# A change to a kernel

A Trainium2 kernel in raw Bass. Each change is traced through the code before it is run; then its result is given, and at the end why.

## The inputs

From the reference program:

~~~python
D_MODEL = 2048
BATCH = 1
SEQ = 256
DEPTH = 1
DEC_BATCH = 8
DEC_SEQ = 16
PAST_LEN = 256
CHUNK = 64
SWA_WIDTH = D_MODEL // 2
GLA_WIDTH = D_MODEL - SWA_WIDTH
SWA_HEAD_DIM = 64
SWA_HEADS = SWA_WIDTH // SWA_HEAD_DIM
SWA_KV_HEADS = max(1, SWA_HEADS // 8)
SWA_GROUP = SWA_HEADS // SWA_KV_HEADS
WINDOW = 128
WINDOW_CHUNKS = WINDOW // CHUNK
BAND = (WINDOW_CHUNKS + 1) * CHUNK
GLA_HEADS = 4
GLA_DV = GLA_WIDTH // GLA_HEADS
GLA_DK = GLA_DV // 2
GLA_GATE_RANK = 16
GLA_GATE_NORM = 16.0
GLA_BLOCK = 16
N_GROUPS = 4
EXPERTS_PER_GROUP = 8
N_EXPERTS = N_GROUPS * EXPERTS_PER_GROUP
TOP_K = 2
EXPERT_HIDDEN = D_MODEL // 4
MOE_BLOCK = 128
N_MOD = 6
EPS = 1e-6
NEG_INF = -1e30
IN_SIZES = (SWA_HEADS * SWA_HEAD_DIM, SWA_KV_HEADS * SWA_HEAD_DIM, SWA_KV_HEADS * SWA_HEAD_DIM,
            GLA_HEADS * GLA_DK, GLA_HEADS * GLA_DK, GLA_HEADS * GLA_DV, GLA_HEADS * GLA_DV,
            GLA_GATE_RANK)
D_IN = sum(IN_SIZES)
~~~

The reference program's inputs, by name, type and shape:

~~~text
x_prompt: float32 [1, 256, 2048]
x_sample: float32 [8, 16, 2048]
cache_swa_k: float32 [1, 8, 128, 2, 64]
cache_swa_v: float32 [1, 8, 128, 2, 64]
state_gla: float32 [1, 8, 4, 128, 256]
c_prompt: float32 [1, 2048]
c_sample: float32 [8, 2048]
g_mix_norm: float32 [1, 2048]
g_ffn_norm: float32 [1, 2048]
w_ada: float32 [1, 2048, 12288]
b_ada: float32 [1, 12288]
w_in: float32 [1, 2048, 4368]
attn_sinks: float32 [1, 16]
w_gla_gate: float32 [1, 16, 512]
b_gla_gate: float32 [1, 512]
g_gla_norm: float32 [1, 256]
w_out: float32 [1, 2048, 2048]
w_router_group: float32 [1, 2048, 4]
b_router_group: float32 [1, 4]
w_router_expert: float32 [1, 2048, 32]
b_router_expert: float32 [1, 32]
w_expert_gate: float32 [1, 32, 2048, 512]
w_expert_up: float32 [1, 32, 2048, 512]
w_expert_down: float32 [1, 32, 512, 2048]
g_final: float32 [2048]
~~~

## The kernel

This version passes the check below. Parts that the changes do not touch are left out, as marked.

~~~python
from contextlib import ExitStack
import concourse.bass as bass
from concourse import mybir
from concourse.alu_op_type import AluOpType as ALU
ACT = mybir.ActivationFunctionType
AX = mybir.AxisListType
F32 = mybir.dt.float32
I32 = mybir.dt.int32
U32 = mybir.dt.uint32
P = 128
D = 2048
KC = D // P
NT = 3
TOK = NT * P
NMOD = 6
DEC_B, DEC_T = 8, 16
WIN, CHUNK, HD = 128, 64, 64
SWA_H, SWA_KV = 16, 2
DK, DV, GH, GB = 128, 256, 4, 16
NE, GRP, EPG = 32, 4, 8
HID = 512
W = 64
NOVER = 2 * TOK // W
QN = 512
EPS = 1e-6
BIG = 4096.0
NEG = -1e30
COL_KV, COL_QB, COL_VB, COL_AB = 1024, 1280, 2304, 4352
PRE = 8
RING = 12
U_ADA0 = 0
U_KVA = 2 * KC
U_T = U_KVA + 3
U_V = U_T + 48
U_ADA4 = U_V + 16
U_OUT = U_ADA4 + 32
U_MOE = U_OUT + 16
UE = 12
def wait_count(eng, sem, n):
    if not isinstance(n, int) or n > 0:
        eng.wait_ge(sem, n)
def peeled(eng, body, times, chain=None, per=0):
    body(0)
    if chain:
        chain.loop_from_one(per)
    with eng.Fori(1, times) as i:
        if chain:
            chain.enter(i, per)
        body(i)
        if chain:
            chain.leave(times)
class Chain:
    def __init__(self, eng, sem):
        self.eng, self.sem, self.n, self.extra, self.at = eng, sem, 0, 0, 0
    def __call__(self, ins):
        ins.then_inc(self.sem, 1)
        self.n += 1
        self.eng.wait_ge(self.sem, self.extra + self.n)
    def count(self, ins):
        ins.then_inc(self.sem, 1)
        self.n += 1
    def wait(self):
        self.eng.wait_ge(self.sem, self.extra + self.n)
    def loop_from_one(self, per):
        self.n -= per
    def enter(self, i, per):
        self.at, self.per, self.extra = self.n, per, i * per
    def leave(self, times):
        assert self.n - self.at == self.per, (self.n - self.at, self.per)
        self.n, self.extra = self.at + times * self.per, 0
def encoder_step(nc, A, O):
    with ExitStack() as ctx:
        def sb(name, shape, dt=F32):
            return ctx.enter_context(nc.sbuf_tensor(name, shape, dt))
        def sem(name):
            return ctx.enter_context(nc.semaphore(name))
        ring = sb("ring", [P, RING * D])
        xbuf = sb("xbuf", [P, NT * D])
        hbuf = sb("hbuf", [P, KC * TOK])
# ... lines 80 to 88 left out
        sinks_s = sb("sinks_s", [P, SWA_KV])
        ident = sb("ident", [P, P])
        tri_lt = sb("tri_lt", [P, P])
        ones = sb("ones", [P, P])
# ... lines 93 to 96 left out
        token = sb("token", [P, 2, NT])
        half = sb("half", [P, 1])
        stat = sb("stat", [P, 64])
        rs = sb("rs", [P, 3, 4])
        rt = low[:, 0:NT * 256].rearrange("p (t c) -> p t c", t=NT)
        gtab = sb("gtab", [P, NE + 1])
        stab = sb("stab", [P, NE])
        dest_i = sb("dest_i", [P, 2 * NT], I32)
        tok_i = sb("tok_i", [P, 2 * NT], I32)
        gate = sb("gate", [P, 2, NT])
        ov_f = hbuf[0:1, 4096:5120]
        ov_i = sb("ov_i", [1, 64], I32)
        cur = sb("cur", [P, 8, 1], I32)
        gcur, scur, ocur_i = cur[:, 0:2, :], cur[:, 2:4, :], cur[:, 4, :]
        ocur = stat[:, 56:60].unsqueeze(2)
        bank = [ctx.enter_context(nc.psum_tensor(f"bank{i}", [P, QN], F32)) for i in range(8)]
        h2_dram = nc.dram_tensor("h2_rows", (2 * TOK, D // 2), F32, kind="Internal").ap()
        y_dram = nc.dram_tensor("y_rows", (4 * TOK, D // 2), F32, kind="Internal").ap()
        slots_dram = nc.dram_tensor("slot_table", (NE * TOK + P, 1), I32, kind="Internal").ap()
        def unit(s):
            return ring[:, s * D:(s + 1) * D]
        arena = ring[:, PRE * D:RING * D]
        x = xbuf[:, :].rearrange("p (t d) -> p t d", t=NT)
        vr = xbuf[:, :].rearrange("p (a t c) -> p a t c", a=2, t=NT)
        hT = hbuf[:, :].rearrange("p (k n) -> p k n", k=KC)
        zT = zbuf[:, :].rearrange("p (k n) -> p k n", k=16)
        crow = zbuf[0:9, 0:D]
        ctmp = dbuf[:, 2560:2704].rearrange("p (k r) -> p k r", k=KC)
        bias = arena[:, 0:2048].rearrange("p (m c) -> p m c", m=4)
        mix_gain = arena[:, 3072:3584]
        ffn_gain = arena[:, 5120:5632]
        modT = arena[:, 7300:7588].rearrange("p (m k r) -> p m k r", m=2, k=KC)
        cT = dbuf[:, 2048:2560].rearrange("p (k r) -> p k r", k=KC)
        empty = arena[:, 7200:7297].bitcast(I32)
        tri_le = arena[:, 6144:6272]
        after = arena[:, 6272:6400]
        tri_gts = arena[:, 6400:6528]
        band = arena[:, 6528:6784]
        par_row = arena[:, 6784:7040].rearrange("p (u n) -> p u n", u=2)
        dec = arena[:, 7040:7136].rearrange("p (h b) -> p h b", h=GH)
        past_kT = arena[:, 0:2048].rearrange("p (b j n) -> p b j n", b=DEC_B, j=SWA_KV)
        kT2 = arena[:, 2048:2816].rearrange("p (j n) -> p j n", j=SWA_KV)
        q_s = hbuf[:, 4096:5120].rearrange("p (b j n) -> p b j n", b=DEC_B, j=SWA_KV)
# ... lines 140 to 144 left out
        PT = dbuf[:, 3072:4096].rearrange("p (u n) -> p u n", u=2)
        lg = arena[:, 0:1536].rearrange("p (t c) -> p t c", t=NT)
        E = arena[:, 1536:3584].rearrange("p (h l n) -> p h l n", h=GH, l=4)
# ... lines 148 to 150 left out
        AT = arena[:, 5632:6144]
# ... lines 152 to 159 left out
        Sin = [dbuf[:, :].rearrange("p (q c) -> p q c", q=4),
               ring[:, D:3 * D].rearrange("p (q c) -> p q c", q=4)]
        r_tmp = [arena[:, 1024 * u:1024 * u + 1024] for u in range(2)]
        kflat = kva[:, :, :].rearrange("p t c -> p (t c)")
# ... lines 164 to 177 left out
        hid = [hbuf[:, 512 + 256 * u:768 + 256 * u] for u in range(2)]
# ... lines 179 to 183 left out
        loaded = [sem(f"loaded{s}") for s in range(RING)]
        unit_used = sem("unit_used")
# ... lines 186 to 207 left out
        h2_out = [sem("h2_out0"), sem("h2_out1"), sem("h2_out2")]
        h2T_ps, h2T_sb, logit_ps = sem("h2T_ps"), sem("h2T_sb"), sem("logit_ps")
        g_arg, g_exp, rank_rdy, rank_ps, dest_rdy = sem("g_arg"), sem("g_exp"), sem("rank_rdy"), sem("rank_ps"), sem("dest_rdy")
        slots_init, slots_set, slots_in, tabs = sem("slots_init"), sem("slots_set"), sem("slots_in"), sem("tabs")
        ov_rdy, xg_zero, gfin_in = sem("ov_rdy"), sem("xg_zero"), sem("gfin_in")
        gat = [sem("gat0"), sem("gat1")]
        sct = [sem("sct0"), sem("sct1")]
        eT_ps, eT_v, eT_a = sem("eT_ps"), sem("eT_v"), sem("eT_a")
        gu_ps, gu_exp, hid_sb, hT_ps, hT_sb = sem("gu_ps"), sem("gu_exp"), sem("hid_sb"), sem("hT_ps"), sem("hT_sb")
        y_v, y_a, moe_done, y_gated = sem("y_v"), sem("y_a"), sem("moe_done"), sem("y_gated")
        yk_in = [sem("yk_in0"), sem("yk_in1"), sem("yk_in2")]
        fin_rs, fin_mul = sem("fin_rs"), sem("fin_mul")
        fin_sum, fin_sq, fin_rdy, fin_out = sem("fin_sum"), sem("fin_sq"), sem("fin_rdy"), sem("fin_out")
        rlog, rstd = sem("rlog"), sem("rstd")
        ocur_rdy = sem("ocur_rdy")
        ocur_in, router_in = sem("ocur_in"), sem("router_in")
        ch_v, ch_a, ch_p, ch_r = sem("ch_v"), sem("ch_a"), sem("ch_p"), sem("ch_r")
        w_ada, w_in, w_out = A["w_ada"][0], A["w_in"][0], A["w_out"][0]
        ada_v = w_ada.rearrange("(k p) (m c) -> p k m c", p=P, m=NMOD)
        in_v = w_in.rearrange("(k p) c -> p k c", p=P)
        out_v = w_out.rearrange("(k p) c -> p k c", p=P)
        eg_v = A["w_expert_gate"][0].rearrange("e (g p r c) f -> p e g r (c f)", g=2, r=2, c=4)
        eu_v = A["w_expert_up"][0].rearrange("e (g p r c) f -> p e g r (c f)", g=2, r=2, c=4)
        ed_v = A["w_expert_down"][0].rearrange("e (k p) d -> p e k d", p=P)
        st_v = A["state_gla"][0].rearrange("b h k v -> b k h v")
        so_v = O["gla_state_sample"][0].rearrange("b h k v -> b k h v")
        yout = [O["y_prompt"][0, 0:P, :], O["y_prompt"][0, P:2 * P, :],
                O["y_sample"].rearrange("b t d -> (b t) d")]
        y_rows = y_dram.rearrange("(k t p g) c -> t p k (g c)", k=2, t=NT, g=2)
        h2_rows = h2_dram.rearrange("(t p g) c -> t p (g c)", t=NT, g=2)
        H2_STEPS = [(q, t, q) for q in range(4) for t in range(2)] + [(4 + q, 2, q) for q in range(4)]
        LOGIT_BANK = (2, 5, 2)
        GATE_BANKS = ((7, 1, 5, 6), (0, 1, 6, 7))
        def steps_done(n):
            return 2 * n if n <= 4 else 4 + n
        GO_BANKS = (5, 6, 7, 1)
        OUTER_BANKS = (0, 2, 3, 4)
        def o_bank(t, h):
            if t == 2:
                return bank[GO_BANKS[h]][:, 0:DV]
            return bank[5 + h // 2][:, (h % 2) * DV:(h % 2 + 1) * DV]
        def loads_before(s):
            return len(range(s, U_MOE, PRE)) if s < PRE else 0
        block = ctx.enter_context(nc.Block())
        @block.sync
        def _(sp):
            sp.dma_start(crow[0:1, :], A["c_prompt"]).then_inc(c_in, 16)
            sp.dma_start(crow[1:9, :], A["c_sample"]).then_inc(c_in, 16)
            for t in range(2):
                sp.dma_start(x[:, t, :], A["x_prompt"][0, t * P:(t + 1) * P, :]).then_inc(x_in, 16)
            sp.dma_start(x[:, 2, :], A["x_sample"].rearrange("b t d -> (b t) d")).then_inc(x_in, 16)
            def fetch(n, src, dst=None, shift=0):
                if n >= PRE:
                    sp.wait_ge(unit_used, n - PRE + 1 + shift)
                dst = unit(n % PRE) if dst is None else dst
                sp.dma_start(dst, src).then_inc(loaded[n % PRE], 16)
            def quad(s):
                return unit(s).rearrange("p (k c) -> p k c", k=4)
            for m in range(2):
                for k in range(KC):
                    fetch(U_ADA0 + m * KC + k, ada_v[:, k, m, :])
            for q in range(2):
                n = U_KVA + q
                fetch(n, in_v[:, 8 * q:8 * q + 8, COL_KV:COL_KV + 256],
                      unit(n % PRE).rearrange("p (k c) -> p k c", k=8))
            n = U_KVA + 2
            fetch(n, in_v[:, :, COL_AB:COL_AB + 16], unit(n % PRE)[:, 0:256].rearrange("p (k c) -> p k c", k=KC))
            with sp.Fori(0, 2) as a:
                n = U_T
                for b in range(2):
                    for q in range(4):
                        fetch(n, in_v[:, 4 * q:4 * q + 4, bass.ds(a * COL_QB + QN * b, QN)], quad(n % PRE), 24 * a)
                        n += 1
                    for k in range(8 * b, 8 * b + 8):
                        fetch(n, ada_v[:, k, bass.ds(a + 2, 1), :].rearrange("p m c -> p (m c)"), None, 24 * a)
                        n += 1
            for i in range(4):
                for q in range(4):
                    n = U_V + 4 * i + q
                    c = COL_VB + QN * ((i + 2) % 4)
                    fetch(n, in_v[:, 4 * q:4 * q + 4, c:c + QN], quad(n % PRE))
            for m in range(2):
                for k in range(KC):
                    fetch(U_ADA4 + m * KC + k, ada_v[:, k, 4 + m, :])
            for i in range(4):
                for q in range(4):
                    n = U_OUT + 4 * i + q
                    if n == U_OUT + 6:
                        sp.wait_ge(s_st[1], 64)
                    fetch(n, out_v[:, 4 * q:4 * q + 4, QN * i:QN * i + QN], quad(n % PRE))
            def expert(e, first):
                for j in range(UE):
                    if first:
                        if j < PRE:
                            last = max(n for n in range(U_MOE) if n % PRE == j)
                            sp.wait_ge(unit_used, last + 1)
                        elif j == PRE:
                            sp.wait_ge(og_sb, NT)
                            sp.wait_ge(s_new, 6)
                            sp.wait_ge(mods, NMOD + 2)
                    else:
                        sp.wait_ge(unit_used, U_MOE + UE * (e - 1) + j + 1)
                    if j < 8:
                        src = (eg_v if j < 4 else eu_v)[:, bass.ds(e, 1), j % 4 // 2, j % 2, :].rearrange("p e f -> p (e f)")
                        dst = unit(j)
                    else:
                        src = ed_v[:, bass.ds(e, 1), j - 8, :].rearrange("p e d -> p (e d)")
                        dst = unit(j)
                    sp.dma_start(dst, src).then_inc(loaded[j], 16)
            expert(0, True)
            with sp.Fori(1, NE) as e:
                expert(e, False)
            sp.wait_ge(ov_rdy, 1)
            n_over = sp.value_load(ov_i[0:1, 0:1], min_val=0, max_val=NOVER)
            with sp.If(n_over > 0):
                with sp.Fori(0, n_over) as i:
                    e = sp.value_load(ov_i[0:1, bass.ds(i + 1, 1)], min_val=0, max_val=NE - 1)
                    for j in range(UE):
                        sp.wait_ge(unit_used, U_MOE + UE * (NE - 1) + UE * i + j + 1)
                        if j < 8:
                            src = (eg_v if j < 4 else eu_v)[:, bass.ds(e, 1), j % 4 // 2, j % 2, :].rearrange("p e f -> p (e f)")
                            dst = unit(j)
                        else:
                            src = ed_v[:, bass.ds(e, 1), j - 8, :].rearrange("p e d -> p (e d)")
                            dst = unit(j)
                        sp.dma_start(dst, src).then_inc(loaded[j], 16)
            with sp.Else():
                sp.nop()
        @block.gpsimd
        def _(pool):
            link = Chain(pool, ch_p)
            g = nc.gpsimd
            link(g.memset(ident[:, :], 0.0))
            link(g.affine_select(out=ident[:, :], in_=ident[:, :], compare_op=ALU.not_equal, fill=1.0, base=0,
                                 pattern=[[-1, P]], channel_multiplier=1))
            link(g.memset(stat[:, :], 0.0))
            g.memset(stat[:, 45:46], EPS).then_inc(ident_ready, 1)
            link(g.memset(ones[:, :], 1.0))
            def blocks(m, strict, value):
                v = m[:, :].rearrange("p (b c) -> p b c", c=GB)
                link(g.memset(m[:, :], value))
                if strict:
                    link(g.affine_select(out=v, in_=v, compare_op=ALU.is_gt, fill=0.0, base=0,
                                         pattern=[[-GB, 8], [-1, GB]], channel_multiplier=1))
                    link(g.affine_select(out=v, in_=v, compare_op=ALU.is_ge, fill=0.0, base=GB - 1,
                                         pattern=[[GB, 8], [0, GB]], channel_multiplier=-1))
                else:
                    link(g.affine_select(out=v, in_=v, compare_op=ALU.is_ge, fill=0.0, base=0,
                                         pattern=[[GB, 8], [1, GB]], channel_multiplier=-1))
# ... lines 357 to 418 left out
            def pairs(m, w):
                v = m.rearrange("p (b u c) -> p b u c", u=2, c=w)
                n, left, right = P // (2 * w), v[:, :, 0, :], v[:, :, 1, :]
                link(g.memset(m, 1.0 / 16.0))
                link(g.affine_select(out=left, in_=left, compare_op=ALU.is_gt, fill=0.0, base=0,
                                     pattern=[[-2 * w, n], [-1, w]], channel_multiplier=1))
                link(g.affine_select(out=left, in_=left, compare_op=ALU.is_ge, fill=0.0, base=w - 1,
                                     pattern=[[2 * w, n], [0, w]], channel_multiplier=-1))
                link(g.affine_select(out=right, in_=right, compare_op=ALU.is_ge, fill=0.0, base=w,
                                     pattern=[[2 * w, n], [1, w]], channel_multiplier=-1))
                link(g.affine_select(out=right, in_=right, compare_op=ALU.is_ge, fill=0.0, base=-w,
                                     pattern=[[-2 * w, n], [0, w]], channel_multiplier=1))
# ... lines 431 to 471 left out
            for t in range(NT):
                pool.wait_ge(h2_v, 8 if t < 2 else 12)
                g.dma_start(h2_rows[t], h2[t % 2]).then_inc(h2_out[t], 16)
            pool.wait_ge(slots_init, 16)
# ... lines 476 to 491 left out
            def settle(c):
                link.count(g.tensor_tensor(stat[0:1, 60 + c:61 + c], stat[0:1, 62:63], stat[0:1, 62:63], ALU.add))
            def gather(idx, u):
                settle(0)
                g.indirect_dma_start(xg[u], None, h2_dram, bass.IndirectOffsetOnAxis(idx.bitcast(U32), 0),
                                     bounds_check=rows_max, oob_is_err=False).then_inc(gat[u], 16)
            def scatter(idx, u):
                settle(1)
                g.indirect_dma_start(y_dram, bass.IndirectOffsetOnAxis(idx.bitcast(U32), 0), ysb[u], None,
                                     bounds_check=pairs_max, oob_is_err=False).then_inc(sct[u], 16)
            link(g.memset(cur[:, :, :], 0))
            def column(out, tab, c):
                link(g.tensor_copy(out, tab[:, bass.ds(c, 1)]))
            column(gcur[:, 0, :], gtab, 0)
            gather(gcur[:, 0, :], 0)
            def expert_rows(i):
                for u in range(2):
                    wait_count(pool, eT_ps, 2 * i + u)
                    column(gcur[:, 1 - u, :], gtab, 2 * i + (u + 1))
                    gather(gcur[:, 1 - u, :], 1 - u)
                    pool.wait_ge(y_v, 2 * i + (u + 1))
                    pool.wait_ge(y_a, 2 * i + (u + 1))
                    column(scur[:, u, :], stab, 2 * i + u)
                    scatter(scur[:, u, :], u)
# ... lines 516 to 522 left out
            with pool.If(n_over > 0):
                with pool.Fori(0, n_over) as i:
                    link.enter(i, 2)
                    at = pool.value_load(ov_i[0:1, bass.ds(i + 1 + NOVER, 1)], min_val=0, max_val=NE * TOK)
                    for q in range(2):
                        g.dma_start(cur[64 * q:64 * q + 64, 4, :], slots_dram[bass.ds(at, W), :]).then_inc(ocur_in, 16)
                    pool.wait_ge(ocur_rdy, i + 1)
                    gather(gcur[:, 0, :], 0)
# ... lines 531 to 549 left out
        def _(pe):
# ... lines 551 to 557 left out
            def x_T(n):
                t, q = n // 4, n % 4
                pe.wait_ge(xn, t + 1)
                if n >= 2:
                    pe.wait_ge(xT_sb, n - 1)
                for k in range(4):
                    last = tr(bank[6 + n % 2][:, k * P:(k + 1) * P], x[:, t, (4 * q + k) * P:(4 * q + k + 1) * P], ident[:, :])
                last.then_inc(xT_ps, 1)
            def landed(n, extra=0):
                pe.wait_ge(loaded[n % PRE], 16 * (n // PRE + 1) + extra)
            def ada(b, n, k, extra=0):
                landed(n, extra)
                for q in range(4):
                    last = mm(bank[b][32 * q:32 * q + 32, :], cT[:, k, :], unit(n % PRE)[:, q * QN:(q + 1) * QN],
                              start=(k == 0), stop=(k == KC - 1))
                last.then_inc(unit_used, 1)
            for m in range(2):
                for k in range(KC):
# ... lines 576 to 586 left out
            def h_chunk(k):
                pe.wait_ge(h_prompt, k + 1)
                pe.wait_ge(h_sample, 2 * (k // 4) + 2)
            for q in range(2):
# ... lines 591 to 593 left out
                for kk_ in range(8):
                    k = 8 * q + kk_
                    h_chunk(k)
                    for t in range(NT):
                        last = mm(bank[t][:, 0:256], hT[:, k, t * P:(t + 1) * P], w[:, kk_, :],
                                  start=(k == 0), stop=(k == KC - 1))
                last.then_inc(unit_used, 1)
            n = U_KVA + 2
            landed(n)
            w = unit(n % PRE)[:, 0:256].rearrange("p (k c) -> p k c", k=KC)
            for k in range(KC):
                r = 32 * (k % 4)
                last = mm(bank[3][r:r + 16, 0:TOK], w[:, k, :], hT[:, k, :], start=(k < 4), stop=(k >= KC - 4))
            last.then_inc(unit_used, 1)
            def block_T(n, extra):
                for q in range(4):
                    landed(n + q, extra)
                    w = unit((n + q) % PRE).rearrange("p (k c) -> p k c", k=4)
                    for kk_ in range(4):
                        k = 4 * q + kk_
                        for c in range(4):
                            last = mm(bank[c][:, 0:TOK], w[:, kk_, c * P:(c + 1) * P], hT[:, k, :],
                                      start=(k == 0), stop=(k == KC - 1))
                    last.then_inc(unit_used, 1)
            def block_V(n, extra):
                for q in range(4):
                    landed(n + q, extra)
                    w = unit((n + q) % PRE).rearrange("p (k c) -> p k c", k=4)
                    for kk_ in range(4):
                        k = 4 * q + kk_
                        for t in range(NT):
                            last = mm(bank[t][:, :], hT[:, k, t * P:(t + 1) * P], w[:, kk_, :],
                                      start=(k == 0), stop=(k == KC - 1))
                    last.then_inc(unit_used, 1)
            with pe.Fori(0, 2) as a:
                for b in range(2):
# ... lines 630 to 726 left out
            def gate_logits(t):
                mm(bank[5 + t][:, :], abT[:, t * P:(t + 1) * P], wgate, start=True, stop=True).then_inc(lg_ps, 1)
# ... lines 729 to 741 left out
            def suffixes(t):
                if t:
                    pe.wait_ge(s_new, t)
                    pe.wait_ge(lg_sb, NT)
                mm(bank[2][:, :], (tri_gts if t == 2 else after)[:, :], lg[:, t, :], start=True, stop=True)
                if t == 1:
                    for h in range(GH):
                        mm(bank[7][:, h * P:(h + 1) * P], lg[:, t, h * P:(h + 1) * P], until, start=True, stop=True)
                for h in range(GH):
                    last = tr(bank[3][:, h * P:(h + 1) * P], zT[:, 12 + h, t * P:(t + 1) * P], ident[:, :])
                last.then_inc(suf_ps, 1)
# ... lines 753 to 768 left out
            def outputs(t):
                pe.wait_ge(a_sb, t + 1)
                if t:
                    pe.wait_ge(ogT_sb, 2 * t)
                for h in range(GH):
                    last = mm(o_bank(t, h), AT[:, h * P:(h + 1) * P], vr[:, 0, t, h * DV:(h + 1) * DV],
                              start=True, stop=(t == 0), skip_group_check=(t == 2))
                    if t == 1:
                        last = mm(o_bank(t, h), pre[:, h, :], state[:, h * DV:(h + 1) * DV], start=False, stop=True)
                if t < 2:
                    last.then_inc(go_ps, 1)
            def states(t):
                pe.wait_ge(kk_sb, t + 1)
                for h in range(GH):
                    last = mm(bank[2 + h // 2][:, (h % 2) * DV:(h % 2 + 1) * DV], kk[:, h * P:(h + 1) * P],
                              vr[:, 0, t, h * DV:(h + 1) * DV], start=True, stop=True)
                last.then_inc(kv_ps, 1)
            def from_states(u):
                pe.wait_ge(s_in[u], 64)
                for h in range(GH):
                    for q in range(4):
                        r = slice(32 * q, 32 * q + 32)
                        last = mm(bank[GO_BANKS[h]][r, 0:DV], qdm[:, u, h, r], Sin[u][:, q, h * DV:(h + 1) * DV],
                                  start=False, stop=(u == 1), skip_group_check=True)
                if u == 1:
                    last.then_inc(go_ps, 1)
            def outer(n):
                if n == 0:
                    pe.wait_ge(kk_sb, 3)
                else:
                    pe.wait_ge(s_new, 2 + n)
                for hh in range(2):
                    h = 2 * (n % 2) + hh
                    for q in range(4):
                        r = slice(32 * q, 32 * q + 32)
                        last = mm(bank[OUTER_BANKS[q]][:, hh * DV:(hh + 1) * DV], kks[n // 2][r, h * P:(h + 1) * P],
                                  vr[r, 0, 2, h * DV:(h + 1) * DV], start=True, stop=True)
                last.then_inc(kv_ps, 1)
            def mixed_T(t):
                pe.wait_ge(og_sb, t + 1)
                for c in range(8):
                    last = tr(bank[5 + c // 4][:, (c % 4) * P:(c % 4 + 1) * P], vr[:, 0, t % 2, c * P:(c + 1) * P], ident[:, :])
                    if c % 4 == 3:
                        last.then_inc(ogT_ps, 1)
# ... lines 813 to 838 left out
            def spread(m, banks, before):
                for kind in range(2):
                    for q in range(4):
                        if kind:
                            pe.wait_ge(gbc_sb, before + q + 1)
                        r = slice(32 * q, 32 * q + 32)
                        mm(bank[banks[q]][:, :], sel[r, kind, :], modr[r, m, :], start=True, stop=True).then_inc(gbc_ps, 1)
            pe.wait_ge(ogT_sb, 2 * NT)
            spread(2, GATE_BANKS[0], 0)
            with pe.Fori(0, 2) as a:
                for b in range(2):
                    for q in range(4):
# ... lines 851 to 853 left out
                        if q == 0:
                            pe.wait_ge(x1, a + 1 if b == 0 else 2 * a + 1)
                            if b:
                                pe.wait_ge(gbc_sb, 8)
                        for kk_ in range(4):
                            k = 4 * q + kk_
                            for t in range(NT):
                                last = mm(bank[3 * b + t][:, :], hT[:, k, t * P:(t + 1) * P], w[:, kk_, :],
                                          start=(k == 0), stop=(k == KC - 1))
                        last.then_inc(unit_used, 1)
            pe.wait_ge(router_in, 128)
            pe.wait_ge(mods, NMOD + 2)
            def spread_norm(n):
                if n == 0:
                    pe.wait_ge(gbc_sb, 8)
                if n == 1:
                    pe.wait_ge(x1, 5)
                if n >= 2:
                    pe.wait_ge(h2_v, steps_done(n - 1))
                r = slice(32 * (n % 4), 32 * (n % 4) + 32)
                b = 6 - 3 * (n % 2)
                mm(bank[b][:, :], sel[r, n // 4, :], modr[r, 4, :], start=True, stop=True)
                mm(bank[b + 1][:, :], sel[r, n // 4, :], modr[r, 3, :], start=True, stop=True).then_inc(bc_ps, 1)
            def logits(t):
                pe.wait_ge(h2T_sb, 8 if t < 2 else 12)
                if t == 2:
                    pe.wait_ge(rank_rdy, 1)
                for k in range(KC):
                    last = mm(bank[LOGIT_BANK[t]][:, 64 * t:64 * t + GRP + NE], hT[:, k, t * P:(t + 1) * P], wr[:, k, :],
                              start=(k == 0), stop=(k == KC - 1))
                last.then_inc(logit_ps, 1)
            spread_norm(0)
            spread_norm(1)
            for s, (n, t, q) in enumerate(H2_STEPS):
# ... lines 888 to 892 left out
                for k in range(4):
                    last = tr(bank[s % 2][:, k * P:(k + 1) * P], h2[t % 2][:, (4 * q + k) * P:(4 * q + k + 1) * P], ident[:, :])
                last.then_inc(h2T_ps, 1)
                if t and n + 2 < 8:
# ... lines 897 to 900 left out
            logits(2)
            pe.wait_ge(rank_rdy, NT)
            for t in range(NT):
                for b in range(t + 1):
                    mm(bank[5][:, t * NE:(t + 1) * NE], (tri_lt if b == t else ones)[:, :], rt[:, b, 96:128],
                       start=(b == 0), stop=(b == t))
            for b in range(NT):
                last = mm(bank[5][:, 3 * NE:4 * NE], ones[:, :], rt[:, b, 96:128], start=(b == 0), stop=(b == NT - 1))
            last.then_inc(rank_ps, 1)
            pe.wait_ge(h2_v, 12)
            spread(5, GATE_BANKS[1], 8)
            pe.wait_ge(dest_rdy, 1)
            pe.wait_ge(ov_rdy, 1)
            pe.wait_ge(gbc_sb, 16)
            def rows_T(u, e, gat_need):
                pe.wait_ge(gat[u], gat_need)
                rows = xg[u].rearrange("p (n c) -> p c n", c=8)
                for c in range(8):
                    last = tr(bank[c // 4][:, (c % 4) * P:(c % 4 + 1) * P], rows[:, c, :], ident[:, :])
                last.then_inc(eT_ps, 1)
            def expert_landed(j, e):
                pe.wait_ge(loaded[j], 16 * loads_before(j) + 16 + e * 16)
            def up(u, e, t_need):
                pe.wait_ge(eT_v, t_need)
                pe.wait_ge(eT_a, t_need)
                for j in range(8):
                    expert_landed(j, e)
                    w = unit(j).rearrange("p (k f) -> p k f", k=4)
                    for kk_ in range(4):
                        k = 4 * (j % 4) + kk_
                        for q in range(2):
                            last = mm(bank[2 + u][64 * q:64 * q + 64, 256 * (j // 4):256 * (j // 4) + 256],
                                      xeT[u][:, k % 8, k // 8, :], w[:, kk_, 256 * q:256 * q + 256],
                                      start=(k == 0), stop=(k == KC - 1))
                    last.then_inc(unit_used, 1)
            def hidden_T(u, e):
                pe.wait_ge(hid_sb, e + 1)
                for c in range(2):
                    last = tr(bank[4][:, c * P:(c + 1) * P], hid[u][:, c * P:(c + 1) * P], ident[:, :])
                last.then_inc(hT_ps, 1)
            def down(u, e):
                pe.wait_ge(hT_sb, e + 1)
                wait_count(pe, y_v, e)
                wait_count(pe, y_a, e)
                for k in range(4):
                    expert_landed(8 + k, e)
                    for n in range(2):
                        for q in range(2):
                            last = mm(bank[5 + n][64 * q:64 * q + 64, :], hidT[u][:, k % 2, k // 2, :],
                                      unit(8 + k)[:, 1024 * q + QN * n:1024 * q + QN * n + QN],
                                      start=(k == 0), stop=(k == 3))
                    last.then_inc(unit_used, 1)
            rows_T(0, 0, 16)
            def two_experts(i):
                for u in range(2):
                    e = 2 * i + u
                    up(u, e, e + 1)
                    rows_T(1 - u, e + 1, 16 * i + 16 * (1 + u))
                    hidden_T(u, e)
                    down(u, e)
# ... lines 961 to 972 left out
        def _(act):
# ... lines 974 to 976 left out
            def inv_rms(sq, n_done, cols, out, n):
                act.wait_ge(sq, n_done)
                af(rs[:, 0, out], stat[:, cols], ACT.Ln, scale=1.0 / n, bias=stat[:, 45:46]).then_inc(rlog, 1)
                rcount[0] += 1
                act.wait_ge(rlog, rcount[0])
                af(rs[:, 0, out], rs[:, 0, out], ACT.Exp, scale=-0.5).then_inc(rstd, 1)
# ... lines 983 to 1000 left out
            for k in range(KC):
                af(hT[:, k, 0:2 * P], hT[:, k, 0:2 * P], ACT.Identity, scale=modT[:, 1, k, 0:1], bias=modT[:, 0, k, 0:1]).then_inc(h_prompt, 1)
            act.wait_ge(unit_used, U_KVA + 3)
            cp(kva[:, 0, :], bank[0][:, 0:256])
            cp(kva[:, 1, :], bank[1][:, 0:256]).then_inc(ev_a, 1)
            with act.Fori(0, 2) as a:
                for b in range(2):
                    act.wait_ge(unit_used, 24 * a + (U_T + 12 * b + 4))
                    for c in range(2):
                        last = cp(zT[:, bass.ds(8 * a + (4 * b + c), 1), :].rearrange("p a n -> p (a n)"), bank[c][:, 0:TOK])
                    last.then_inc(ev_a, 1)
            vflat = xbuf[:, :].rearrange("p (a c) -> p a c", a=2)
            def sigmoid_exp(t):
                if t == 2:
                    act.wait_ge(silu_sb, 1)
                af(r_tmp[t % 2], vr[:, 1, t, :], ACT.Exp, scale=-1.0).then_inc(r_exp, 1)
            for i in range(4):
                act.wait_ge(unit_used, U_V + 4 * i + 4)
                for c in range(2):
                    o = 1024 * c + QN * (i % 2)
# ... lines 1021 to 1033 left out
            for s in range(24 + 3):
# ... lines 1035 to 1042 left out
                if 0 <= s - 2 < 24:
# ... lines 1044 to 1048 left out
                    if r < 8:
                        v = lambda a: a.rearrange("p (u k n) -> p u k n", u=2, k=2)[:, :, 0, :]
                        cp(v(dst), v(src[:, :])).then_inc(pT_sb, 1)
                    elif r < 16:
                        cp(dst, src[:, :]).then_inc(pT_sb, 1)
                    else:
                        cp(dst[:, 0:256], src[:, 0:256])
                        cp(dst[0:16, 256:512], src[0:16, 256:512]).then_inc(pT_sb, 1)
                if 0 <= s - 3 < 24:
                    r = s - 3
                    act.wait_ge(o_ps, r + 1)
                    src = bank[6][:, 0:P]
                    if r < 16:
                        cp(hT[:, r % 8, (r // 8) * P:(r // 8 + 1) * P], src).then_inc(o_sb, 1)
                    else:
                        b = r - 16
                        cp(hT[:, 0:8, 256 + 16 * b:272 + 16 * b], src.rearrange("p (c n) -> p c n", c=8)).then_inc(o_sb, 1)
            def log1p_exp(t):
                act.wait_ge(lg_ps, t + 1)
                link(af(lg[:, t, :], bank[5 + t][:, :], ACT.Abs))
                link(af(lg[:, t, :], lg[:, t, :], ACT.Exp, scale=-1.0))
                af(lg[:, t, :], lg[:, t, :], ACT.Ln, bias=1.0).then_inc(lg_ln, 1)
# ... lines 1071 to 1083 left out
            def suffix_exps(t):
                act.wait_ge(suf_ps, t + 1)
                if t == 1:
                    af(pre.rearrange("p h n -> p (h n)"), bank[7][:, :], ACT.Exp)
                if t:
                    act.wait_ge(kk_sb, t)
                af(esuf, bank[2][:, :], ACT.Exp).then_inc(suf_exp, 1)
            def head_norms(t):
                act.wait_ge(go_ps, t + 1)
                for h in range(GH):
                    last = af(ogsq[:, (h % 2) * DV:(h % 2 + 1) * DV], o_bank(t, h), ACT.Square, accum_out=stat[:, 48 + h:49 + h])
                    if h % 2 and h < 3:
                        link(last)
                last.then_inc(osq, 1)
                inv_rms(osq, t + 1, slice(48, 52), slice(0, 4), DV)
            def mixed_copy(t):
                for q in range(2):
                    act.wait_ge(ogT_ps, 2 * t + q + 1)
                    cp(hT[:, 8 + 4 * q:12 + 4 * q, t * P:(t + 1) * P], bank[5 + q][:, :].rearrange("p (k c) -> p k c", k=4)).then_inc(ogT_sb, 1)
# ... lines 1103 to 1139 left out
            def rows_copy(u, n):
                act.wait_ge(eT_ps, n + 1)
                cp(xeT[u][:, 4:8, :, :].rearrange("p c q s -> p (c q s)"), bank[1][:, :]).then_inc(eT_a, 1)
            def exp_gate(u, e):
                act.wait_ge(gu_ps_need(e)[0], gu_ps_need(e)[1])
                af(sg[u], bank[2 + u][:, 0:256], ACT.Exp, scale=-1.0).then_inc(gu_exp, 1)
            def gu_ps_need(e):
                return unit_used, U_MOE + 8 + e * UE
            def y_copy(u, e, sct_need):
                act.wait_ge(hT_ps, e + 1)
                cp(hidT[u].rearrange("p c q s -> p (c q s)"), bank[4][:, 0:256]).then_inc(hT_sb, 1)
                act.wait_ge(unit_used, U_MOE + UE + e * UE)
                wait_count(act, sct[u], sct_need)
                cp(ysb[u][:, QN:2 * QN], bank[6][:, :]).then_inc(y_a, 1)
# ... lines 1154 to 1156 left out
            def two_experts(i):
                for u in range(2):
                    e = 2 * i + u
                    exp_gate(u, e)
                    rows_copy(1 - u, e + 1)
                    y_copy(u, e, 16 * i)
# ... lines 1163 to 1175 left out
            def gated(t):
                act.wait_ge(yk_in[t], 16)
                af(yk[t][:, 0, :], yk[t][:, 0, :], ACT.Copy, scale=gate[:, 0, t:t + 1]).then_inc(y_gated, 1)
# ... lines 1179 to 1192 left out
        def _(dve):
# ... lines 1194 to 1199 left out
            def refine(done, cols, out, n):
                y, m, w = (rs[:, q, out] for q in range(3))
                dve.wait_ge(rstd, done)
                link_(ts(m, stat[:, cols], 1.0 / n, EPS, ALU.mult, ALU.add))
                link_(tt(w, y, y, ALU.mult))
                link_(tt(w, w, m, ALU.mult))
                link_(ts(w, w, -0.5, 1.5, ALU.mult, ALU.add))
                link_(tt(y, y, w, ALU.mult))
# ... lines 1208 to 1216 left out
            dve.wait_ge(bias_in, 16 * 12)
            dve.wait_ge(unit_used, KC)
            tt(modr[:, 0, :], bank[4][:, :], bias[:, 0, :], ALU.add).then_inc(mods, 1)
            dve.wait_ge(unit_used, 2 * KC)
            tt(modr[:, 1, :], bank[5][:, :], bias[:, 1, :], ALU.add).then_inc(mods, 1)
            dve.wait_ge(mods, 2)
            stt(modr[:, 1, :], modr[:, 1, :], 1.0, mix_gain, ALU.add, ALU.mult).then_inc(mods, 1)
            for m in range(2):
                dve.wait_ge(modT_ps, m + 1)
                src = bank[6 + m][:, :].rearrange("p (c g r) -> p g c r", c=4, g=4)[:, :, :, 0:9]
                cp(modT[:, m, :, :].rearrange("p (g c) r -> p g c r", g=4), src).then_inc(modT_sb, 1)
            dve.wait_ge(modT_sb, 2)
            dve.wait_ge(xT_sb, 12)
            for q in range(4):
                hs = hT[:, 4 * q:4 * q + 4, 256:384].rearrange("p k (b n) -> p k b n", b=DEC_B)
                for m, op in ((1, ALU.mult), (0, ALU.add)):
                    c = modT[:, m, 4 * q:4 * q + 4, 1:9].unsqueeze(3).broadcast_to([P, 4, DEC_B, DEC_T])
                    tt(hs, hs, c, op).then_inc(h_sample, 1)
                    if m == 1:
                        dve.wait_ge(h_sample, 2 * q + 1)
            dve.wait_ge(unit_used, U_KVA + 3)
            cp(kva[:, 2, :], bank[2][:, 0:256])
            for q in range(4):
                last = cp(abT[32 * q:32 * q + 16, :], bank[3][32 * q:32 * q + 16, 0:TOK])
            last.then_inc(ev_v, 1)
            with dve.Fori(0, 2) as a:
                for b in range(2):
                    dve.wait_ge(unit_used, 24 * a + (U_T + 12 * b + 4))
                    for c in range(2, 4):
                        last = cp(zT[:, bass.ds(8 * a + (4 * b + c), 1), :].rearrange("p a n -> p (a n)"), bank[c][:, 0:TOK])
                    last.then_inc(ev_v, 1)
                dve.wait_ge(unit_used, 24 * a + (U_T + 24))
                m = bass.ds(a + 2, 1)
                tt(modr[:, m, :].rearrange("p m c -> p (m c)"), bank[4][:, :],
                   bias[:, m, :].rearrange("p m c -> p (m c)"), ALU.add).then_inc(mods, 1)
            vflat = xbuf[:, :].rearrange("p (a c) -> p a c", a=2)
            def silu_gain(t):
                dve.wait_ge(r_exp, t + 1)
                s_ = r_tmp[t % 2]
                link(ts(s_, s_, 1.0, None, ALU.add))
                link(v.reciprocal(s_, s_))
                link(tt(vr[:, 1, t, :], vr[:, 1, t, :], s_, ALU.mult))
                r4 = vr[:, 1, t, :].rearrange("p (h n) -> p h n", h=GH)
                tt(r4, r4, gheadb[:, :].unsqueeze(1).broadcast_to([P, GH, DV]), ALU.mult).then_inc(silu_sb, 1)
            for i in range(4):
                dve.wait_ge(unit_used, U_V + 4 * i + 4)
                o = 2048 + QN * (i % 2)
                cp(vflat[:, 1 - i // 2, o:o + QN], bank[2][:, :]).then_inc(ev_v, 1)
# ... lines 1265 to 1275 left out
            last.then_inc(kdup_sb, 1)
            dve.wait_ge(unit_used, U_ADA4)
            for j in range(SWA_KV):
                for b in range(DEC_B):
# ... lines 1280 to 1311 left out
            def soft_b(s):
                st = stat[:, 8 + 8 * (s % 2):16 + 8 * (s % 2)]
                n = (P * (s // 8 + 1)) if s < 16 else 144
                dve.wait_ge(p_exp, s + 1)
                link(tt(st[:, 4:6], st[:, 4:6], st[:, 2:4], ALU.add))
                link(v.reciprocal(st[:, 4:6], st[:, 4:6]))
                for u in range(2):
                    p = sS[s % 3][:, u * n:(u + 1) * n]
                    last = ts(p, p, st[:, 4 + u:5 + u], None, ALU.mult)
                last.then_inc(p_sb, 1)
            def late_mod(m):
                dve.wait_ge(unit_used, U_ADA4 + KC * (m - 3))
                tt(modr[:, m, :], bank[7][:, :], modr[:, m, :], ALU.add).then_inc(mods, 1)
            for s in range(25):
# ... lines 1326 to 1333 left out
            def log_sigmoid(t):
                dve.wait_ge(lg_ln, t + 1)
                stt(lg[:, t, :], bank[5 + t][:, :], 0.0, lg[:, t, :], ALU.min, ALU.subtract).then_inc(lg_sb, 1)
# ... lines 1337 to 1358 left out
            def keys(t):
                dve.wait_ge(suf_exp, t + 1)
                if t == 1:
                    link(cp(dec[:, :, 0], pre[:, :, P - 1]))
                    tt(pre, zT[:, 8:12, t * P:(t + 1) * P], pre, ALU.mult)
                if t == 2:
                    for u in range(2):
                        last = stt(kks[u], bank[3][:, :], par_col[:, u:u + 1], esuf, ALU.mult, ALU.mult)
                else:
                    last = tt(kk, bank[3][:, :], esuf, ALU.mult)
                last.then_inc(kk_sb, 1)
            def masked(t):
                dve.wait_ge(a_ps, t + 1)
                if t:
                    dve.wait_ge(go_ps, t)
                tt(AT.rearrange("p (h n) -> p h n", h=GH), bank[4][:, :].rearrange("p (h n) -> p h n", h=GH),
                   (tri_le if t == 2 else causal)[:, :].unsqueeze(1).broadcast_to([P, GH, P]), ALU.mult).then_inc(a_sb, 1)
            def new_state(t):
                dve.wait_ge(kv_ps, t + 1)
                if t == 0:
                    for q in range(2):
                        last = cp(state[:, 2 * DV * q:2 * DV * (q + 1)], bank[2 + q][:, :])
                else:
                    for h in range(GH):
                        c = slice(h * DV, (h + 1) * DV)
                        last = stt(state[:, c], state[:, c], dec[:, h, 0:1], bank[2 + h // 2][:, (h % 2) * DV:(h % 2 + 1) * DV],
                                   ALU.mult, ALU.add)
                last.then_inc(s_new, 1)
            def sample_states(n):
                dve.wait_ge(kv_ps, 3 + n)
                u = n // 2
                for hh in range(2):
                    h = 2 * (n % 2) + hh
                    c = slice(h * DV, (h + 1) * DV)
                    for q in range(4):
                        S = Sin[u][:, q, c]
                        last = stt(S, S, dec[:, h, 16 + 2 * q + u:17 + 2 * q + u], bank[OUTER_BANKS[q]][:, hh * DV:(hh + 1) * DV],
                                   ALU.mult, ALU.add)
                last.then_inc(s_new, 1)
            def gated_norm(t):
                dve.wait_ge(osq, t + 1)
                refine(t + 2, slice(48, 52), slice(0, 4), DV)
                dve.wait_ge(kv_ps, min(t, 1) + 1)
                if t == 2:
                    dve.wait_ge(ogT_ps, 2)
                for h in range(GH):
                    c = slice(h * DV, (h + 1) * DV)
                    last = stt(vr[:, 0, t % 2, c], o_bank(t, h), rs[:, 0, h:h + 1], vr[:, 1, t, c], ALU.mult, ALU.mult)
                last.then_inc(og_sb, 1)
# ... lines 1408 to 1434 left out
            with dve.Fori(0, 2) as a:
                link.enter(a, 6)
                for b in range(2):
                    dve.wait_ge(unit_used, 8 * a + (U_OUT + 4 * b + 4))
                    dve.wait_ge(x1, 2 * a + (b + 1))
                    for t in range(NT):
# ... lines 1441 to 1459 left out
            for t in range(NT):
                R = rt[:, t, :]
# ... lines 1462 to 1537 left out
            def rows_copy(u, n):
                dve.wait_ge(eT_ps, n + 1)
                cp(xeT[u][:, 0:4, :, :].rearrange("p c q s -> p (c q s)"), bank[0][:, :]).then_inc(eT_v, 1)
            def hidden(u, e):
                dve.wait_ge(gu_exp, e + 1)
                link(ts(sg[u], sg[u], 1.0, None, ALU.add))
                link(v.reciprocal(sg[u], sg[u]))
                link(tt(sg[u], sg[u], bank[2 + u][:, 0:256], ALU.mult))
                tt(hid[u], sg[u], bank[2 + u][:, 256:512], ALU.mult).then_inc(hid_sb, 1)
            def y_copy(u, e, sct_need):
                dve.wait_ge(unit_used, U_MOE + UE + e * UE)
                wait_count(dve, sct[u], sct_need)
                cp(ysb[u][:, 0:QN], bank[5][:, :]).then_inc(y_v, 1)
            rows_copy(0, 0)
            def two_experts(i):
                for u in range(2):
                    e = 2 * i + u
                    hidden(u, e)
                    rows_copy(1 - u, e + 1)
                    y_copy(u, e, 16 * i)
# ... lines 1558 to 1579 left out
            def normed(t):
                refine(t + 6, slice(t, t + 1), slice(t, t + 1), D)
                if t < 2:
                    dve.nop().then_inc(fin_rs, 1)
                    return
                stt(x[:, t, :], x[:, t, :], rs[:, 0, t:t + 1], gfin, ALU.mult, ALU.mult).then_inc(fin_rdy, 1)
# ... lines 1586 to 1594 left out
_INS = ["x_prompt", "x_sample", "cache_swa_k", "cache_swa_v", "state_gla", "c_prompt", "c_sample", "g_mix_norm",
# ... lines 1596 to 1598 left out
_OUTS = [("y_prompt", (1, 256, 2048)), ("y_sample", (8, 16, 2048)), ("swa_k_prompt", (1, 1, 128, 2, 64)),
# ... lines 1600 to 1602 left out
def kernel(**inputs):
# ... lines 1604 to 1609 left out
    for name in _INS:
        a = _np.ascontiguousarray(inputs[name])
        arrays[f"in_{name}"] = a
        ins[name] = nc.dram_tensor(f"in_{name}", a.shape, _mybir.dt.from_np(a.dtype), kind="ExternalInput").ap()
    for name, shape in _OUTS:
        outs[name] = nc.dram_tensor(f"out_{name}", shape, _mybir.dt.float32, kind="ExternalOutput").ap()
# ... lines 1616 to 1619 left out
~~~

## The check

Each version is built for the chip and then run in the instruction-level simulator with its race detector on. The run must end, and the outputs must be finite and agree with the reference within bounds. A version can fail by a data race, a semaphore race, a deadlock, NaN or inf, wrong values, a read of memory that it has not written, or a refusal by the build. The simulator fills memory that was never written with NaN and refuses most reads of bytes that still belong to an earlier tile.

## Change 1, to the kernel above

~~~diff
--- before.py
+++ after.py
@@ -115,6 +115,8 @@
         slots_dram = nc.dram_tensor("slot_table", (NE * TOK + P, 1), I32, kind="Internal").ap()
         def unit(s):
             return ring[:, s * D:(s + 1) * D]
+        def unit_pair(s):
+            return ring[:, s * D:(s + 2) * D]
         arena = ring[:, PRE * D:RING * D]
         x = xbuf[:, :].rearrange("p (t d) -> p t d", t=NT)
         vr = xbuf[:, :].rearrange("p (a t c) -> p a t c", a=2, t=NT)
@@ -226,9 +228,9 @@
         ada_v = w_ada.rearrange("(k p) (m c) -> p k m c", p=P, m=NMOD)
         in_v = w_in.rearrange("(k p) c -> p k c", p=P)
         out_v = w_out.rearrange("(k p) c -> p k c", p=P)
-        eg_v = A["w_expert_gate"][0].rearrange("e (g p r c) f -> p e g r (c f)", g=2, r=2, c=4)
-        eu_v = A["w_expert_up"][0].rearrange("e (g p r c) f -> p e g r (c f)", g=2, r=2, c=4)
-        ed_v = A["w_expert_down"][0].rearrange("e (k p) d -> p e k d", p=P)
+        eg_v = A["w_expert_gate"][0].rearrange("e (g p c) f -> p e g (c f)", g=2, c=8)
+        eu_v = A["w_expert_up"][0].rearrange("e (g p c) f -> p e g (c f)", g=2, c=8)
+        ed_v = A["w_expert_down"][0].rearrange("e (q p c) d -> p e q (c d)", q=2, c=2)
         st_v = A["state_gla"][0].rearrange("b h k v -> b k h v")
         so_v = O["gla_state_sample"][0].rearrange("b h k v -> b k h v")
         yout = [O["y_prompt"][0, 0:P, :], O["y_prompt"][0, P:2 * P, :],
@@ -296,24 +298,19 @@
                         sp.wait_ge(s_st[1], 64)
                     fetch(n, out_v[:, 4 * q:4 * q + 4, QN * i:QN * i + QN], quad(n % PRE))
             def expert(e, first):
-                for j in range(UE):
+                for j in range(0, UE, 2):
                     if first:
                         if j < PRE:
-                            last = max(n for n in range(U_MOE) if n % PRE == j)
+                            last = max(n for n in range(U_MOE) if n % PRE == j + 1)
                             sp.wait_ge(unit_used, last + 1)
                         elif j == PRE:
                             sp.wait_ge(og_sb, NT)
                             sp.wait_ge(s_new, 6)
                             sp.wait_ge(mods, NMOD + 2)
                     else:
-                        sp.wait_ge(unit_used, U_MOE + UE * (e - 1) + j + 1)
-                    if j < 8:
-                        src = (eg_v if j < 4 else eu_v)[:, bass.ds(e, 1), j % 4 // 2, j % 2, :].rearrange("p e f -> p (e f)")
-                        dst = unit(j)
-                    else:
-                        src = ed_v[:, bass.ds(e, 1), j - 8, :].rearrange("p e d -> p (e d)")
-                        dst = unit(j)
-                    sp.dma_start(dst, src).then_inc(loaded[j], 16)
+                        sp.wait_ge(unit_used, U_MOE + UE * (e - 1) + j + 2)
+                    half_v = (eg_v, eu_v, ed_v)[j // 4][:, bass.ds(e, 1), j % 4 // 2, :]
+                    sp.dma_start(unit_pair(j), half_v.rearrange("p e f -> p (e f)")).then_inc(loaded[j], 16)
             expert(0, True)
             with sp.Fori(1, NE) as e:
                 expert(e, False)
@@ -322,15 +319,10 @@
             with sp.If(n_over > 0):
                 with sp.Fori(0, n_over) as i:
                     e = sp.value_load(ov_i[0:1, bass.ds(i + 1, 1)], min_val=0, max_val=NE - 1)
-                    for j in range(UE):
-                        sp.wait_ge(unit_used, U_MOE + UE * (NE - 1) + UE * i + j + 1)
-                        if j < 8:
-                            src = (eg_v if j < 4 else eu_v)[:, bass.ds(e, 1), j % 4 // 2, j % 2, :].rearrange("p e f -> p (e f)")
-                            dst = unit(j)
-                        else:
-                            src = ed_v[:, bass.ds(e, 1), j - 8, :].rearrange("p e d -> p (e d)")
-                            dst = unit(j)
-                        sp.dma_start(dst, src).then_inc(loaded[j], 16)
+                    for j in range(0, UE, 2):
+                        sp.wait_ge(unit_used, U_MOE + UE * (NE - 1) + UE * i + j + 2)
+                        half_v = (eg_v, eu_v, ed_v)[j // 4][:, bass.ds(e, 1), j % 4 // 2, :]
+                        sp.dma_start(unit_pair(j), half_v.rearrange("p e f -> p (e f)")).then_inc(loaded[j], 16)
             with sp.Else():
                 sp.nop()
         @block.gpsimd
@@ -919,6 +911,7 @@
                     last = tr(bank[c // 4][:, (c % 4) * P:(c % 4 + 1) * P], rows[:, c, :], ident[:, :])
                 last.then_inc(eT_ps, 1)
             def expert_landed(j, e):
+                j -= j % 2
                 pe.wait_ge(loaded[j], 16 * loads_before(j) + 16 + e * 16)
             def up(u, e, t_need):
                 pe.wait_ge(eT_v, t_need)
@@ -935,8 +928,9 @@
                     last.then_inc(unit_used, 1)
             def hidden_T(u, e):
                 pe.wait_ge(hid_sb, e + 1)
+                units = hid[u].rearrange("p (n c) -> p c n", c=2)
                 for c in range(2):
-                    last = tr(bank[4][:, c * P:(c + 1) * P], hid[u][:, c * P:(c + 1) * P], ident[:, :])
+                    last = tr(bank[4][:, c * P:(c + 1) * P], units[:, c, :], ident[:, :])
                 last.then_inc(hT_ps, 1)
             def down(u, e):
                 pe.wait_ge(hT_sb, e + 1)
~~~

### Trace

1. The diff, hunk by hunk.
- `unit_pair(s)` is new: columns s*2048 to (s+2)*2048 of `ring`.
- `eg_v`, `eu_v` lose the `r` axis. `ed_v` changes its row order from `(k p)` to `(q p c)`.
- `expert` on sync: six transfers in place of twelve, waits on `unit_used` changed, increments only on `loaded[0,2,4,6,8,10]`.
- The overflow loop on sync: the same pairing.
- `expert_landed` on PE: `j -= j % 2`.
- `hidden_T` on PE: `hid[u]` is read with stride 2 into `bank[4]`.

2. Gate and up layout. The old row is g*1024 + p*8 + r*4 + c, with unit j holding g = j%4//2 and r = j%2. The new row is g*1024 + p*8 + c, c in 0..7, each with 512 columns, so a pair has 4096 elements per partition. The first 2048 are c = 0..3 (unit j), the rest c = 4..7 (unit j+1). `(eg_v, eu_v, ed_v)[j // 4]` gives gate for j = 0,2, up for 4,6 and down for 8,10. In `up`, k = 4*(j%4)+kk_ pairs `xeT[u][:, k % 8, k // 8, :]` with c = k%8, g = k//8. The contents are the same as before.

3. Down layout. Do the hidden rows still meet the right weight rows? `ed_v` now puts row 256q + 2p + c in unit 8+2q+c. `up` puts hidden columns 256q..256q+255 on partitions 64q..64q+63 of `hid[u]`. The new transpose takes columns 2n+c, so partition n of block c holds hidden index 256q + 2n + c. `down` uses `hidT[u][:, k % 2, k // 2, :]` with unit 8+k, so c = k%2 and q = k//2. For k = 3, p = 5 both sides name 256+10+1 = 267. This closes. The strided operand has shape [128, 128], steps from dim 0 by one row, and is an SBUF read by TensorE. The cacheline cost is speed only.

4. Counts on `loaded`. For expert 0, j = 3 becomes 2 and the wait is 16*loads_before(2)+16. `loads_before(2)` counts 2, 10, ..., 146, which is 19, so the value is 320. The pair transfer adds one 16 to `loaded[2]`, reaching 320 after all 19 earlier fetches. For e = 31 the wait is 320+496 = 816, matching 19+32 = 51 transfers. For j = 9 it becomes 8, value 16+16e, also matched. The odd semaphores receive no expert increments, and no printed expert wait names them. The totals agree.

5. Steady reuse. For e = 1, j = 0 the wait is `U_MOE + UE * (e - 1) + j + 2` = 147+2 = 149: both units 0 and 1 of expert 0 are used. For j = 10 it is 159, both units 10 and 11. For e = 31, j = 10 the value is 147+360+12 = 519 = 147+12*31. PE can release every unit of expert e-1 without loads of expert e beyond those already allowed: its `rows_T` for the next expert waits on `gat`, not on weights. No cycle appears there. The overflow waits have the same form: i = 0, j = 0 gives 147+372+2 = 521, the second unit of expert 31.

6. First expert, the handover from the old ring. The constants are U_KVA = 32, U_T = 35, U_V = 83, U_ADA4 = 99, U_OUT = 131, U_MOE = 147. The last fetch is n = 146, and 146 % 8 = 2. The last users per slot are: 0: 144, 1: 145, 2: 146, 3: 139, 4: 140, 5: 141, 6: 142, 7: 143.
The new line takes `n % PRE == j + 1`.
- j = 0: last = 145, wait `unit_used` >= 146. It covers slots 0 (144) and 1 (145).
- j = 2: last = 139, wait >= 140. Slot 3 is covered, but slot 2 was last used by n = 146 and needs 147.
- j = 4: last = 141, wait >= 142, with slot 4 needing 141.
- j = 6: last = 143, wait >= 144, with slot 6 needing 143.
Is the odd slot's last use always the later of the pair? Not for pair (2,3), where the order wraps.

7. Can anything else order the j = 2 transfer after n = 146? Sync's strongest earlier `unit_used` wait is 146, from j = 0. That value is posted by the last matmul of n = 145. The 147th increment comes from `last.then_inc(unit_used, 1)` after the matmuls of n = 146, which is a=1, b=1, q=3 of the output projection. The `og_sb`, `s_new` and `mods` waits stand at j == PRE, after the j = 2 issue. The j = 0 transfer is not waited for by sync. In the old code j = 2 waited for 147 itself, and that wait is gone.
So sync can issue `sp.dma_start(unit_pair(2), ...)`, writing ring columns 4096..8191, while PE still runs its 12 matmuls (4 `kk_` times 3 `t`) reading `w[:, kk_, :]` from columns 4096..6143. Neither program order nor a semaphore orders the two. Lines 851 to 853 are left out, but they precede these matmuls on PE and cannot order sync behind their completion.

8. The earlier transfer into the same slot. Fetch 146 writes `unit(2)` and adds to `loaded[2]`. `unit_used` >= 146 proves only units up to 145 consumed, hence not that fetch 146 has landed. The pair write is also unordered against that write; the Trainium skill's DMA page says that two DMAs through the same engine or queue are not ordered, and the completion semaphore is what orders them. As a consequence the two increments of `loaded[2]` can be in flight together, so a wait for 304 (19*16) for n = 146 could be met by a mixture. That is a second, related fault on the semaphore, narrower in time: fetch 146 was allowed from `unit_used` >= 139, seven units earlier.

9. The arena units. j = 8 keeps the `j == PRE` waits and now writes units 8 and 9; j = 10 follows on the same engine's program, after those waits. Slots 1 and 2 as `Sin[1]` are guarded by `sp.wait_ge(s_st[1], 64)` before fetch U_OUT+6 = 137, which stands earlier on sync. No new gap there.

10. Weighing. Layouts, transfer counts and steady-state waits hold. The fault is the expert 0 wait for j = 2: 140 (146 inherited) where 147 is needed. The unordered write against the matmul reads of slot 2 exists on every schedule, since the released value precedes those reads. Wrong numbers in the output projection depend on timing; they and the `loaded[2]` mixture rank behind it. The forecast is a data race on ring unit 2.

Verdict before the run: it fails with a data race (chance of passing: 4 in 100).

### Result

The version failed with a data race.

~~~text
RaceCondition: Single-core race (core 0)
WRITE(ring) without proper synchronization with prior op READ(ring) which is PE instruction #1683, but this WRITE is only synchronized with PE instructions through #1680. The current op is SDMA packets on HWDGE queue of SP (qSPDynamicHW) engines 0,1,2,3,4,5,6,7,8,9,10,11,12,13,14,15 (#153 on engine 0).
Prior Instruction I-2807 :  PE Matmult out=[dt.float32@bank5_set:[[512, 128], [1, 512]]] in=[dt.float32@ring_set+4096:[[24576, 128], [1, 512]], dt.float32@hbuf_set+4864:[[6144, 128], [1, 128]]] start_tensor_calc=False stop_tensor_calc=False tile_size=(128, 128) tile_position=(0, 0) 
Current Instruction I-454 :  SP DMACopy wait:S[unit_used]>=140 out=[dt.float32@ring_set+4096:[[24576, 128], [1, 4096]]] in=[dt.float32@in_w_expert_gate_set+524288:[[4096, 128], [1, 4096]]] queue=qSPDynamicHW mode=Copy oob_is_err=True cce_op=AluOpType.bypass single_packet=False ant_dge_precooked=True  update:S[loaded2]+=16
~~~

## Trying a fix

Step 6 found this fault. I-454 is the `j = 2` pair write to `ring` from 4096, released at `unit_used` >= 140, while I-2807 still reads slot 2. The wait must cover the later last use of slots 2 and 3, which is 147.

~~~diff
--- before.py
+++ after.py
@@ -302,5 +302,5 @@
                     if first:
                         if j < PRE:
-                            last = max(n for n in range(U_MOE) if n % PRE == j + 1)
+                            last = max(n for n in range(U_MOE) if n % PRE in (j, j + 1))
                             sp.wait_ge(unit_used, last + 1)
                         elif j == PRE:
~~~

The four first-expert waits become 146, 147, 142 and 144, so every pair starts after both slots' last readers. The wait for 147 also follows the landing of fetch 146, since PE waited for it, which keeps the counts on `loaded[2]` apart. PE reaches 147 without expert weights, so no cycle is added. The remaining risk is a fault hidden behind the first one, in the strided transpose or the overflow path, part of which is not printed; the layouts and counts agree. Chance of passing: 92 in 100.

The patched version passed the check.

The run confirms that a wait for 147 at j = 2 is enough in the simulator; the patched version was not run on a chip. It cures the fault: it restores the bound of the old code and keeps the six paired transfers. It gives up only the too early start of the second pair, behind which the later pairs stand in sync's program order. That PE waited for fetch 146 to land rests on the left-out lines 851 to 853, so the try guessed there. No other printed handover needs mending.

## Why change 1 failed

The rule is that a reused ring slot needs the count of its own last reader, and a transfer over two slots needs the larger of the two counts. It comes from the ring code, where `fetch` fills `unit(n % PRE)`. Before the change, j = 2 was protected by its own `n % PRE == j` wait.

A chip can be harmed too: the Trainium skill's architecture overview calls unsynchronised concurrent access to the same memory a real hazard, and expert gate weights could enter the output projection (not run).

The trace in hindsight. The forecast was right. Step 6 decided it, by listing the last unit of every slot and finding that pair (2,3) wraps; step 7 supplied the inherited 146, which agrees with the message's #1680 as the end of unit 145. The recounts hold: 19 loads give 304 and then 320, 51 give 816, and the steady waits are 149, 159, 519 and 521. Step 8's mixture on `loaded[2]` is a sound second fault, not run alone: 288 plus parts of two transfers could meet 304. The patched version lacks it, since a count of 147 implies that unit 146 has been read and, given the landing wait, had landed. That landing wait likely stands in the left-out lines 851 to 853, and step 8 leans on it. The patched version's pass supports the layout and count closings in steps 2 to 5 in the simulator; whether the check's inputs reach the overflow loop is not shown, so the overflow waits rest on the count alone.

To carry over. When one transfer replaces two into neighbouring ring slots, compute the last user of each covered slot and wait for the larger count, unless an earlier wait on the issuing engine already covers it; where the ring's final unit falls on the lower slot of a pair, the higher slot is not the later one.
